# A change to a kernel

A Trainium2 kernel in raw Bass. Each change is traced through the code before it is run; then its result is given, and at the end why.

## The inputs

From the reference program:

~~~python
D_MODEL = 1024
BATCH = 1
SEQ = 512
DEPTH = 1
N_META = 16
N_HEADS = 8
HEAD_DIM = 128
ATTN_WIDTH = N_HEADS * HEAD_DIM
N_IDX_HEADS = 8
IDX_DIM = 64
TOPK_MAX = 256
CONV_WIDTH = D_MODEL
CONV_K = 3
D_FF = ((8 * D_MODEL // 3 + 255) // 256) * 256
Q_BLOCK = 128
EPS = 1e-6
IDX_SCALE = (N_IDX_HEADS ** -0.5) * (IDX_DIM ** -0.5)
_PROJ_SIZES = [ATTN_WIDTH, ATTN_WIDTH, ATTN_WIDTH,
               N_IDX_HEADS * IDX_DIM, IDX_DIM, N_IDX_HEADS,
               CONV_WIDTH, CONV_WIDTH, CONV_WIDTH,
               D_MODEL, D_MODEL]
PROJ_WIDTH = int(sum(_PROJ_SIZES))
PROJ_SPLITS = [int(s) for s in np.cumsum(_PROJ_SIZES)[:-1]]
CHUNK = 64
MIX = D_MODEL
W_LRU = MIX // 2
LRU_BLOCKS = 8
LRU_BW = W_LRU // LRU_BLOCKS
LRU_C = 8.0
CONV_A = 4
SB_HEADS = 4
SB_DH = MIX // 4 // SB_HEADS
SB_W = SB_HEADS * SB_DH
DF_HEADS = 4
DF_DV = MIX // 4 // DF_HEADS
DF_DQK = DF_DV // 2
DF_W = DF_HEADS * DF_DV
D_FF_2 = ((8 * D_MODEL // 3 + 255) // 256) * 256
CONV_FF = 3
def setup_inputs(seed=0):
    out = dict(first_inputs(seed))
    for name, value in second_inputs(seed + 1).items():
        if name != "x":
            out[name + "_2"] = value
    return out
def setup_inputs(seed=0):
    import zlib
    import numpy as np
    out = dict(_drawn_inputs(seed))
    spreads = {}
    factors = {'norm_ffn_g': 3.501,
     'norm1_g_2': 3.212,
     'conv_a_b_2': 8.476,
     'b_rgate_2': 35.903,
     'b_igate_2': 33.338,
     'lam_k1_2': 8.0,
     'subln_g_2': 28.665,
     'norm2_g_2': 11.413,
     'conv_ff_b_2': 23.593,
     'final_g_2': 22.953}
    for name, (base, spread) in spreads.items():
        noise = np.random.default_rng([zlib.crc32(name.encode()), seed]).standard_normal(out[name].shape)
        drawn = base * np.exp(spread * noise) if base else spread * noise
        out[name] = __import__('jax').numpy.asarray(drawn.astype(out[name].dtype))
    for name, factor in factors.items():
        out[name] = (out[name] * factor).astype(out[name].dtype)
    return out
~~~

## The kernel

This version passes the check below. Parts that the changes do not touch are left out, as marked.

~~~python
from contextlib import ExitStack
import numpy as np
import concourse.bass as bass
from concourse import mybir
F32 = mybir.dt.float32
F32R = mybir.dt.float32r
I32 = mybir.dt.int32
ALU = mybir.AluOpType
ACT = mybir.ActivationFunctionType
AX = mybir.AxisListType
P = 128
D = 1024
KC = D // P
T = 512
META = 16
N = T + META
WIDE = 576
HALF = N // 2
CONV_AT = META - 4
CONV_HALF = (N - CONV_AT) // 2
# ... lines 21 to 23 left out
IDX_HEADS, IDX_DIM = 8, 64
TOPK = min(256, N // 4)
# ... lines 26 to 32 left out
FFC = FF // P
# ... lines 34 to 41 left out
TAKEN = -3e38
SENTINEL = 3e38
# ... lines 44 to 67 left out
DF_UNITS = [(2 * c + h, b) for c in range(2) for b in range(QB) for h in range(2)]
# ... lines 69 to 73 left out
EXT = [META + P * (b + 1) for b in range(QB)]
# ... lines 75 to 80 left out
def two_blocks(nc, x, meta_tokens, norm_mix_g, w_in, w_attn_out, conv_w, w_conv_out, w_out, norm_ffn_g, w_gate,
# ... lines 82 to 84 left out
    with ExitStack() as ctx:
# ... lines 86 to 88 left out
        def region(nbytes):
            at = top[0]
            top[0] += (nbytes + 63) // 64 * 64
            return [at, top[0]]
# ... lines 93 to 108 left out
        ones = solo("ones", [P, P])
# ... lines 110 to 113 left out
        VEC = solo("VEC", [P, 3, P])
# ... lines 115 to 121 left out
        RS = solo("RS", [P, 2])
        RINV = solo("RINV", [P, 4])
        small = solo("small", [P, 128])
# ... lines 125 to 128 left out
        r_b = region(4 * (HEADS * N + 5 * D))
        b0 = r_b[0]
        KT = place(r_b, "KT", [P, HEADS, N])
# ... lines 132 to 134 left out
        XM = place(rb2, "XM", [META, D])
# ... lines 136 to 153 left out
        r_x = region(4 * KC * N)
# ... lines 155 to 161 left out
        r_u = region(4 * KC * N)
        u0 = r_u[0]
        U = place(r_u, "U", [P, KC, N])
# ... lines 165 to 172 left out
        KI = place(rg2, "KI", [P, N])
        WIT = place(rg2, "WIT", [P, N])
# ... lines 175 to 178 left out
        r_s = region(4 * QB * (PADS + N))
        s0 = r_s[0]
        S = place(r_s, "S", [P, QB, PADS + N])
# ... lines 182 to 184 left out
        BIAS = place(rs3, "BIAS", [P, 2, T])
# ... lines 186 to 190 left out
        DG = place(r_t, "DG", [P, N])
        SQM = place(r_t, "SQM", [META, D])
        TM = place(r_t, "TM", [P, KC, META])
        rt2 = again(r_t, t0)
        RL = place(rt2, "RL", [P, 2, N])
        VTT = place(rt2, "VTT", [P, 2, N])
        rt3 = again(r_t, t0)
        LT = place(rt3, "LT", [P, 2, N])
# ... lines 199 to 222 left out
        r_a = region(2 * 4 * KC * N)
        a0 = r_a[0]
        X_AT = r_a[1] - 2 * 4 * KC * WIDE + 4 * (WIDE - N)
        assert (X_AT + 4 * META) % 256 == 0 and X_AT >= t0 + 4 * 10 * T
        r_operand = [X_AT, r_a[1] + 4 * (WIDE - N)]
# ... lines 228 to 233 left out
        assert top[0] + 4 * (WIDE - N) <= nc.sbuf_usable_end, top
        PS = ctx.enter_context(nc.psum_tensor("PS", [P, 8, BANK], F32))
# ... lines 236 to 246 left out
        DF_S = PS[:, 4:8, :]
# ... lines 248 to 267 left out
        mix_normed, mix_turned = sem("mix_normed"), sem("mix_turned")
        meta_gained, meta_normed = sem("meta_gained"), sem("meta_normed")
# ... lines 270 to 310 left out
        df_qk, df_max, df_exp, df_p, df_turned, df_pt, df_pv, df_o = (
            sem(n) for n in ("df_qk", "df_max", "df_exp", "df_p", "df_turned", "df_pt", "df_pv", "df_o"))
# ... lines 313 to 325 left out
        EARLY, RSTD_META, RSTD_MIX = PS[:, 3, :], PS[:, 1, 0:META], PS[:, 3, :]
        META_NORMED = PS[:, 1, META:META + P].rearrange("p (k m) -> p k m", m=META)
# ... lines 328 to 331 left out
        def cols(ap, w):
            return ap.rearrange("p (a n) -> p a n", a=2) if w == N else ap
        def halves(kc=KC):
            return range(kc // 2), range(kc // 2, kc)
        def conv_cols(c):
            return U[:, bass.ds(c, 1), CONV_AT:N].rearrange("p o (a n) -> p (o a) n", a=2)
# ... lines 338 to 347 left out
        def _(sp):
# ... lines 349 to 363 left out
            def rows(at, tile, src, n):
                sp.dma_start(VR[at:at + n, tile, :], src).then_inc(vec_loaded, 16)
            def flat(v):
                return v.rearrange("o (c p) -> (o c) p", p=P)
            for at, v in ((V_FFN, norm_ffn_g), (V_N1, norm1_g), (V_CAB, conv_a_b), (V_BR, b_rgate),
                          (V_BI, b_igate), (V_LAM, lru_lambda), (V_N2, norm2_g)):
                rows(at, 0, flat(v), v.shape[1] // P)
            for at, v in ((V_FIN, norm_final_g), (V_FIN2, final_g)):
                rows(at, 0, v.rearrange("(c p) -> c p", p=P), KC)
# ... lines 373 to 440 left out
        def _(pool):
            pool.memset(ident[:], 0.0).then_inc(const_step, 1)
            pool.memset(ones[:], 1.0).then_inc(const_step, 1)
# ... lines 444 to 485 left out
        def _(pe):
            mm = nc.tensor.matmul
# ... lines 488 to 491 left out
            def panel(name, i, at, rhs, ready, wide=0, rows=P, kc=KC, ks=None, owner=None, fresh=False):
# ... lines 493 to 495 left out
                if ks[0] == 0:
                    pe.wait_ge(w_ready, at + (FIRST[name] + 1))
                    who = owner or OWNER[name]
                    if owner is None:
                        back = 3 if name in FOUR_DEEP and not fresh else 1
                        pe.wait_ge(freed[who], at + (LETGO[name][who] - back))
                parts = [(WH, rh), (WL, rh), (WH, rl)]
                last = None
                for k in ks:
                    for n, (w, a) in enumerate(parts):
                        if ready is not None and n == 0 and k == kc - 1:
                            pe.wait_ge(a_hi if ready[0] is a_lo else b_hi, ready[1] + k + 1)
                        elif ready is not None and (n == 0 or n == 2 and k == kc - 1):
                            pe.wait_ge(ready[0], ready[1] + k + 1)
                        st, sp_ = k == 0 and n == 0, k == kc - 1 and n == 2
                        if wide:
                            for h in range(2):
                                into = PX if name == "ki" else PJ[:, s]
                                last = mm(into[0:rows, h, 0:wide], w[:, w_at, k, 0:rows], a[:, k, h * wide:(h + 1) * wide], start=st, stop=sp_)
                        else:
                            last = mm(bank_of(name, i)[0:rows], w[:, w_at, k, 0:rows], a[:, k, :], start=st, stop=sp_)
# ... lines 517 to 529 left out
            def stage(name, rhs, ready, late=0, sums=None, then=None, together=False, head=None, kc=KC, **kw):
# ... lines 531 to 564 left out
                    for j in range(SLOTS):
                        if first == 0 and j == 1:
                            entered(name)
                        panel(name, first + j, first + j, rhs, ready, kc=kc, fresh=fresh and first == 0 and j < 2, **kw)
                elif turns:
                    assert not fresh or first
                    with pe.Fori(0, turns) as i:
                        for j in range(SLOTS):
                            if first == 0 and j == 1:
                                entered(name)
                            panel(name, j, i * SLOTS + (first + j), rhs, ready, kc=kc, **kw)
            def late_sum(name):
                pe.wait_ge(ss_added[name], KC + 2)
                mm(PX[:, 0, 0:T], ones[:], SS[:], start=True, stop=True).then_inc(ss_summed[name], 1)
            a_wide = (XH[:, :, 0:N], XL[:, :, 0:N])
            a_x = (XH[:, :, META:N], XL[:, :, META:N])
            a_conv = (XH[:, :, CONV_AT:N], XL[:, :, CONV_AT:N])
            a_t = (AH[:, :, :], AL[:, :, :])
            b_t = (BH[:, :, :], BL[:, :, :])
            mix = (a_lo, A_USE["mix"])
            pe.wait_ge(consts_ready, 5)
            pe.wait_ge(meta_loaded, 16)
            for k in range(KC):
                nc.tensor.transpose(EARLY[:, k * META:(k + 1) * META], XM[:, k * P:(k + 1) * P], ident[0:META, 0:META])
            nc.tensor.transpose(EYE, ident[:], ident[:])
            for k in range(KC):
                if k == 2:
                    pe.wait_ge(gain_loaded, 16)
                    nc.tensor.transpose(EARLY[:, P:P + KC], VR[V_MIX:V_MIX + KC, 0, :], ident[0:KC, 0:KC]).then_inc(gain_turned, 1)
                if k % (KC // 2) == 0:
                    pe.wait_ge(x_loaded[k // (KC // 2)], 16)
                if k >= 6:
                    pe.wait_ge(h0_ready, k - 5)
                if k == KC - 1:
                    pe.wait_ge(gain_ready, 1)
                    pe.wait_ge(dg_act, 2)
                    pe.wait_ge(dg_dve, 3)
                    mm(RSTD_META, ones[0:META, :], DG[0:META, T:N], start=True, stop=True)
                    mm(RSTD_MIX, ones[:], DG[:, 0:T], start=True, stop=True).then_inc(mix_turned, 1)
                for t in range(QB):
                    last = nc.tensor.transpose(ROWS_T[k][:, t * P:(t + 1) * P], XR[:, t, k * P:(k + 1) * P], ident[:])
                last.then_inc(xt_done, 1)
            pe.wait_ge(h0_ready, 4)
            for n in range(KEPT_BUSY):
                nc.tensor.transpose(UNREAD, ident[:], ident[:])
            def first_keys(k):
                panel("ki", 0, 0, a_wide, mix, wide=HALF, rows=IDX_DIM + IDX_HEADS, ks=[k])
            def first_queries(c, k):
                panel("qi", c, c, a_x, mix, ks=[k], owner="here")
            pe.wait_ge(h0_ready, 4)
            pe.wait_ge(meta_lo, 1)
            first_keys(0)
            first_keys(1)
            pe.wait_ge(h0_ready, KC)
            first_queries(0, 0)
            first_queries(0, 1)
            for k in (2, 3):
                first_keys(k)
                first_queries(0, k)
            for k in range(4):
                first_queries(1, k)
            for k in range(4, KC):
                first_keys(k)
                first_queries(0, k)
            for k in range(4, KC):
                first_queries(1, k)
            for p in (2, 3):
                panel("qi", p, p, a_x, mix)
            pe.wait_ge(vec_loaded, 16 * 14)
            for t, rows in enumerate((V_ROWS, 88, 88)):
                last = nc.tensor.transpose(PB7[:, t * P:t * P + rows], VR[0:rows, t, :], ident[0:rows, 0:rows])
            last.then_inc(vec_done, 1)
            pe.wait_ge(freed["act"], LETGO["qi"]["act"])
            for b in range(QB):
                last = nc.tensor.transpose(PB6[:, b * 8:b * 8 + 8], WIT[64:72, META + b * P:META + (b + 1) * P], ident[64:72, 64:72])
            last.then_inc(wq_done, 1)
            def index_product(n):
# ... lines 642 to 647 left out
                last = mm(dst[:, 0:min(EXT[b], BANK)], lhs, KI[r:r + 64, 0:min(EXT[b], BANK)], start=True, stop=True)
                if EXT[b] > BANK:
                    last = mm(dst[:, BANK:EXT[b]], lhs, KI[r:r + 64, BANK:EXT[b]], start=True, stop=True)
# ... lines 651 to 666 left out
            def v_turn(par, c):
# ... lines 668 to 671 left out
                nc.tensor.transpose(PX[0:META, 1, 0:P], VTT[:, par, T:N], ident[:]).then_inc(v_turned, 1)
# ... lines 673 to 682 left out
            def qk(i, r, u):
# ... lines 684 to 687 left out
                last = mm(PX[:, 0, 0:min(EXT[b], BANK)], QS[:, u % 2], head[:, 0:min(EXT[b], BANK)], start=True, stop=True)
                if EXT[b] > BANK:
                    last = mm(PX[:, 1, 0:EXT[b] - BANK], QS[:, u % 2], head[:, BANK:EXT[b]], start=True, stop=True)
                last.then_inc(qk_done, 1)
            def turn_p(i, r, u):
# ... lines 693 to 697 left out
                nc.tensor.transpose(TAIL_P[0:META, 0:P], LT[:, u % 2, (b + 1) * P:EXT[b]], ident[:]).then_inc(p_turned, 1)
            def pv(i, r, u):
                j, b = units[u]
                at = bass.ds(i * (4 * P) + (2 * r + j) * P, P)
                pe.wait_ge(pt_ready, i * (2 * NU) + (r * NU + u + 2))
                pe.wait_ge(ys_ready, i * (2 * NU) + (r * NU + u + 1))
                for t in range(b + 1):
                    mm(PB7[:, 0:P], PT[:, u % 2, t * P:(t + 1) * P], V[:, t, at], start=t == 0, stop=False)
                mm(PB7[:, 0:P], PT[:, u % 2, 4 * P:5 * P], V[:, b + 1, at],
# ... lines 707 to 740 left out
            def between_sums():
                pe.wait_ge(ss_added["n1"], KC + 2)
                mm(PX[:, 0, 0:T], ones[:], SS[:], start=True, stop=True)
                mm(PX[:, 1, 0:T], ones[:], SSB[:], start=True, stop=True).then_inc(ss_summed["n1"], 1)
# ... lines 745 to 747 left out
            for c in range(COUNT["dqk"]):
# ... lines 749 to 752 left out
                for g in range(2):
                    mm(RGATE[g], WR[:, g, c, :], XC[:, c, :], start=True, stop=True).then_inc(rg_done, 1)
# ... lines 755 to 761 left out
            def sb_logits(c):
# ... lines 763 to 769 left out
                for i in SB_SEGS:
                    for h in range(2):
                        r = 64 * h
                        last = mm(SB_SET[h][:, SBO[i]:SBO[i] + SBW[i]], SQK[r:r + 64, 2 + c, i * P:(i + 1) * P], SQK[r:r + 64, c, i * P:T],
# ... lines 774 to 776 left out
            def sb_tails(n):
                pe.wait_ge(sb_soft, n + 1)
                for i in SB_SEGS:
                    for j in range(i, QB):
                        last = mm(SB_SET[n % 2][:, SBO[i] + (j - i) * P:SBO[i] + SBW[i]], tri[:] if j == i else nones[:],
                                  SBX[:, n % 2, SBO[j]:SBO[j] + SBW[j]], start=False, stop=True, skip_group_check=True)
                last.then_inc(tail_done, 1)
            def sb_out(c):
                pe.wait_ge(sb_w, 2 * c + 2)
                for i in range(QB):
                    for h in range(2):
                        r, n = 64 * h, 2 * c + h
                        last = mm(SB_SET[h][r:r + 64, i * P:T], V2[:, i, n * 64:(n + 1) * 64], SBX[:, h, SBO[i]:SBO[i] + SBW[i]],
# ... lines 790 to 792 left out
            def df_scores(d):
# ... lines 794 to 799 left out
                for m in range(4):
                    r = 32 * m
                    last = mm(DF_S[:, m, 0:(b + 1) * P], DQK[r:r + 32, n // 2, b * P:(b + 1) * P], DQK[r:r + 32, 2 + n // 2, 0:(b + 1) * P],
# ... lines 803 to 816 left out
            def df_out(u):
                n, b = DF_UNITS[u]
                pe.wait_ge(df_pt, u + 1)
                for t in range(b + 1):
                    last = mm(DF_T[u % 2][:, 0:64], PT2[:, u % 2, t * P:(t + 1) * P], V2[:, t, 256 + n * 64:256 + (n + 1) * 64],
# ... lines 822 to 856 left out
            def last_rows(j, b, k):
# ... lines 858 to 860 left out
                for n, (w, a) in enumerate(((WH, AH), (WH, AL), (WL, AH))):
                    last = mm(WO2_BANKS[b], w[:, s, 4 * k + b, :], a[:, M2_KC + k, :], start=k == 0 and n == 0, stop=k == 1 and n == 2)
# ... lines 863 to 901 left out
            def totals(squares, first):
                for b in range(QB):
                    last = mm(TOTALS[:, b:b + 1], squares[:, b * P:(b + 1) * P], ones[:, 0:1], start=first and b == 0, stop=not first,
# ... lines 905 to 918 left out
            for b in range(1, QB):
                if b == QB - 1:
                    pe.wait_ge(rt_ready["fin2"], 1)
                turn_rows(b, range(KC)).then_inc(out_turned, 1)
        @block.scalar
        def _(act):
            go = nc.scalar.activation
            for e, credit in ((freed["act"], CREDIT), (v_ready, 1), (pt_ready, 1), (y_ready, 1)):
                act.sem_inc(e, credit)
            act.dma_start(XM[:], meta_tokens).then_inc(meta_loaded, 16)
            act.dma_start(VR[V_MIX:V_MIX + KC, 0, :], norm_mix_g.rearrange("o (c p) -> (o c) p", p=P)).then_inc(gain_loaded, 16)
            act.wait_ge(const_step, 8)
            go(small[:, 127:128], eps_t[:], ACT.Sqrt)
            act.wait_ge(meta_loaded, 16)
            act.wait_ge(sums_cleared, 1)
            go(SQM[:], XM[:], ACT.Square, accum_out=small[0:META, 68:69]).then_inc(sq_act, 1)
            def residual_rows(k):
                act.wait_ge(xt_done, k + 1)
                go(H0[:, k], ROWS_T[k], ACT.Copy).then_inc(h0_ready, 1)
            def high(k):
                act.wait_ge(mix_normed, k + 1)
                go(XH[:, k, META:N], NORMED[k % 2], ACT.Copy).then_inc(a_hi, 1)
            for h in range(2):
                act.wait_ge(x_loaded[h], 16)
                for t in range(2):
                    go(SQX[:, h, t], XR[:, t, h * T:(h + 1) * T], ACT.Square, accum_out=small[:, 64 + 5 * h + t:65 + 5 * h + t]).then_inc(sq_act, 1)
                if h == 0:
                    act.wait_ge(gain_turned, 1)
                    go(VEC[:, 0, V_MIX:V_MIX + KC], EARLY[:, P:P + KC], ACT.Copy).then_inc(gain_ready, 1)
                    residual_rows(0)
            act.wait_ge(sq_total, 1)
            go(small[:, 79:84], small[:, 74:79], ACT.Sqrt, bias=eps_t[:], scale=1.0 / D).then_inc(root_ready, 1)
            residual_rows(1)
            act.wait_ge(rstd_mix, 1)
            for t in range(2, QB):
                go(DG[:, t * P:(t + 1) * P], ident[:], ACT.Copy, scale=small[:, 84 + t:85 + t]).then_inc(dg_act, 1)
            for k in range(2, 6):
                residual_rows(k)
            act.wait_ge(meta_normed, 1)
            go(XH[:, :, 0:META], META_NORMED, ACT.Copy).then_inc(meta_hi, 1)
            high(0)
            residual_rows(6)
            high(1)
            residual_rows(7)
            for k in range(2, KC):
                high(k)
            act.wait_ge(h0_ready, KC)
            act.dma_start(h_scratch, H0[:]).then_inc(h_stored, 16)
            def slot_of(name, i):
                return (FIRST[name] + i) % 2
            def after(name, at):
                act.wait_ge(panel_done, at + (FIRST[name] + 1))
            after("ki", 0)
            go(cols(KI[0:64, :], N), PX[0:64, :, 0:HALF], ACT.Copy).then_inc(ki_ready, 1)
            go(cols(WIT[64:72, :], N), PX[64:72, :, 0:HALF], ACT.Copy).then_inc(freed["act"], 1)
            act.wait_ge(ki_ready, 1)
            act.dma_start(KI[64:128, :], KI[0:64, :]).then_inc(ki_twin, 16)
            def copies(name, dst, wide=False):
                with act.Fori(0, COUNT[name] // 2) as i:
                    for j in range(2):
                        s = slot_of(name, j)
                        after(name, i * 2 + j)
                        if wide:
                            go(cols(dst(i * 2 + j), N), PJ[:, s, :, 0:HALF], ACT.Copy).then_inc(freed["act"], 1)
                        else:
                            go(dst(i * 2 + j), PJ[:, s, 0, :], ACT.Copy).then_inc(freed["act"], 1)
            copies("qi", lambda c: pick(QI, c))
            act.wait_ge(vec_done, 1)
            go(VEC[:, 0, KC:V_ROWS], PB7[:, KC:V_ROWS], ACT.Copy)
            for t in (1, 2):
                last = go(VEC[:, t, 0:4 * FFC], PB7[:, t * P:t * P + 4 * FFC], ACT.Copy)
            last.then_inc(vec_ready, 1)
            per_half = QB * IDX_HEADS // (2 * COUNT["q"])
            for h in range(2 * COUNT["q"]):
                for n in range(h * per_half, (h + 1) * per_half):
                    E = EXT[n // IDX_HEADS]
                    act.wait_ge(idx_done, n + 1)
                    if n >= 2:
                        act.wait_ge(score_step, n - 1)
                    go(RL[:, n % 2, 0:E], INDEX_BANKS[n % 2][:, 0:E], ACT.Relu).then_inc(relu_done, 1)
# ... lines 999 to 1002 left out
            def v_copy(par, c):
                after("v", c)
                go(cols(VTT[:, par, :], N), PJ[:, slot_of("v", par), :, 0:HALF], ACT.Copy).then_inc(freed["act"], 1)
            def v_values(c):
                act.wait_ge(v_turned, c + 1)
                at = bass.ds(c * P, P)
                go(V[:, 0:4, at], PX[:, 0, :].rearrange("p (t d) -> p t d", t=4), ACT.Copy)
                go(V[0:META, 4, at], PX[0:META, 1, 0:P], ACT.Copy).then_inc(v_ready, 1)
# ... lines 1011 to 1021 left out
            go(small[:, 4:8], small[:, 0:4], ACT.Exp, scale=-1.0).then_inc(cl_exp, 1)
# ... lines 1023 to 1032 left out
            def gate_turns(i, last=False):
                def stage_q(u):
# ... lines 1035 to 1038 left out
                    go(QS[:, u % 2], QT[:, bass.ds(i * 2 + j, 1), b * P:(b + 1) * P].rearrange("p o n -> p (o n)"),
                       ACT.Copy, scale=ATT_SCALE).then_inc(qs_ready, 1)
                stage_q(0)
                stage_q(1)
                for s in range(NU + 4):
                    j = s // 2
                    if s % 2 == 1 and j < 6 and j % 3 != 0:
                        act.wait_ge(panel_done, i * 6 + (FIRST["gates"] + j + 1))
                        go(pick(GA if j % 3 == 1 else GB, i * 2 + j // 3), PJ[:, slot_of("gates", j), 0, :],
                           ACT.Tanh, scale=0.5).then_inc(freed["act"], 1)
# ... lines 1049 to 1054 left out
                    if 0 <= s - 1 < NU:
# ... lines 1056 to 1059 left out
                        go(PT[0:META, u % 2, 4 * P:5 * P], TAIL_P[0:META, 0:P], ACT.Copy).then_inc(pt_ready, 1)
                    if s < NU:
                        b = units[s][1]
                        act.wait_ge(max_ready, i * NU + (s + 1))
                        go(LT[:, s % 2, 0:EXT[b]], LT[:, s % 2, 0:EXT[b]], ACT.Exp, bias=NMX[:, s % 2:s % 2 + 1],
                           accum_out=RS[:, s % 2:s % 2 + 1]).then_inc(exp_done, 1)
                    if s + 2 < NU:
                        stage_q(s + 2)
                    if last and s in (NU, NU + 1):
                        act.wait_ge(qk_done, HEADS * QB)
                        act.wait_ge(freed["dve"], LETGO["co"]["dve"])
                        for k in halves()[s - NU]:
                            go(AH[:, k], U[:, k, META:N], ACT.Copy).then_inc(a_hi, 1)
# ... lines 1073 to 1088 left out
            def feed(norm_name, stage_name, gain, dst, hi, per=1):
                with act.Fori(0, KC // 2) as i:
                    for j in range(2):
# ... lines 1092 to 1094 left out
                        elif j == 0:
                            act.wait_ge(freed["dve"], i + (LETGO[stage_name]["dve"] + 1))
                        if dst is not None:
                            act.sem_inc(act_seen, 1)
                            go(pick(dst, c), pick(H, c), ACT.Identity, bias=zero_t[:], scale=VEC[:, 0, bass.ds(c + gain, 1)]).then_inc(hi, 1)
# ... lines 1100 to 1102 left out
            def root(name):
                act.wait_ge(ss_summed[name], 1)
                go(ROOT[:], PX[:, 0, 0:T], ACT.Sqrt, bias=eps_t[:], scale=1.0 / D).then_inc(rt_ready[name], 1)
            feed("ffn", "wo", V_FFN, BH, b_hi)
            root("ffn")
            for g, (c0, n) in enumerate(GROUPS):
                name = f"gu{g}"
                with act.Fori(0, n // 2) as i:
                    for j in range(2):
                        q = i * 2 + j
                        act.wait_ge(gate_scaled, q + (c0 + 1))
                        go(SG[:, j], T1[:, j], ACT.Tanh, scale=0.5).then_inc(tanh_ready, 1)
# ... lines 1115 to 1117 left out
            with act.Fori(0, KC // 2) as i:
                for j in range(2):
# ... lines 1120 to 1122 left out
                    go(pick(BH, c), pick(H, c), ACT.Identity, bias=zero_t[:], scale=GF1[:, bass.ds(c, 1)]).then_inc(b_hi, 1)
# ... lines 1124 to 1126 left out
                    go(SQB[:, j], pick(H, c), ACT.Square, scale=VEC[:, 0, bass.ds(c + V_FIN, 1)]).then_inc(sq_ready["n1"], 1)
            act.wait_ge(fin_ms, 1)
            go(ROOT[:], R[:], ACT.Sqrt, bias=eps2_t[:], scale=1.0 / D).then_inc(rt_ready["n1"], 1)
            go(RF[:], PX[:, 0, 0:T], ACT.Sqrt, bias=eps_t[:], scale=1.0 / D).then_inc(rt_ready["n1"], 1)
# ... lines 1131 to 1134 left out
            def df_exp_of(u):
                E = (DF_UNITS[u][1] + 1) * P
                act.wait_ge(df_max, u + 1)
                for m in range(2):
                    at = 2 * (u % 4) + m
                    l = L[u // 2 % 2][:, u % 2, m, 0:E]
                    go(l, l, ACT.Exp, bias=small[:, 48 + at:49 + at], accum_out=small[:, 56 + at:57 + at]).then_inc(df_exp, 1)
            def df_turned_copy(u):
                E = (DF_UNITS[u][1] + 1) * P
                act.wait_ge(df_turned, u + 1)
                go(PT2[:, u % 2, 0:E], DF_T[u % 2][:, 0:E], ACT.Copy).then_inc(df_pt, 1)
            def df_result(u):
# ... lines 1147 to 1149 left out
                go(OSQ[:, u % 2], DF_T[u % 2][:, 0:64], ACT.Square, scale=r1, accum_out=small[:, 64 + 4 * b + n:65 + 4 * b + n]).then_inc(oc_sq, 1)
                go(OC[:, b, n * 64:(n + 1) * 64], DF_T[u % 2][:, 0:64], ACT.Identity, bias=zero_t[:], scale=r1).then_inc(df_o, 1)
            for c in range(4):
                act.wait_ge(freed["dve"], LETGO["xa"]["dve"] + c + 1)
                go(XC[:, c], XA[:, c, 3:T + 3], ACT.Identity, bias=VEC[:, 0, V_CAB + c:V_CAB + c + 1],
                   scale=VEC[:, 0, V_CAW + 12 + c:V_CAW + 13 + c]).then_inc(xc_base, 1)
            def decays(c):
                act.wait_ge(rg_done, 2 * c + 1)
                go(RP[:, c], RGATE[0], ACT.Tanh, bias=small[:, 24 + c:25 + c], scale=0.5).then_inc(rg_tanh, 1)
                act.wait_ge(rg_done, 2 * c + 2)
                go(IP[:, c], RGATE[1], ACT.Tanh, bias=small[:, 28 + c:29 + c], scale=0.5).then_inc(rg_tanh, 1)
                act.wait_ge(rg_tanh, 2 * c + 2)
                go(TH[:, c], RP[:, c], ACT.Tanh, bias=small[:, 20 + c:21 + c], scale=small[:, 20 + c:21 + c]).then_inc(lru_a, 1)
                act.wait_ge(lru_a, 3 * c + 1)
                go(RP[:, c], RP[:, c], ACT.Exp, bias=small[:, 16 + c:17 + c], scale=small[:, 16 + c:17 + c]).then_inc(lru_a, 1)
# ... lines 1165 to 1168 left out
            def gelu_square(h):
                act.wait_ge(freed["dve"], LETGO["ya"]["dve"] + 2 * h + 2)
                go(GY[:, 2 * h:2 * h + 2], YA[:, 2 * h:2 * h + 2], ACT.Square, scale=GELU_ROOT).then_inc(gelu_sq, 1)
# ... lines 1172 to 1174 left out
            go(TH[:], TH[:], ACT.Sqrt, scale=0.25).then_inc(lru_root, 1)
            def sb_decline(n):
# ... lines 1177 to 1182 left out
                go(x, x, ACT.Exp, scale=-1.0).then_inc(act_step, 1)
            def sb_log(n):
                x = SBX[:, n % 2]
                act.wait_ge(act_step, 2 * n + 2)
                go(x, x, ACT.Ln, bias=ones[:, 0:1]).then_inc(sb_ln, 1)
# ... lines 1188 to 1198 left out
            for d in range(1, DF_PAIRS + 1):
# ... lines 1200 to 1212 left out
                if d in (5, 7):
                    h = d // 2 - 2
                    act.wait_ge(gelu_in, h + 1)
                    go(GY[:, 2 * h:2 * h + 2], GY[:, 2 * h:2 * h + 2], ACT.Tanh, scale=GELU_C).then_inc(gelu_t, 1)
            act.wait_ge(oc_sq, len(DF_UNITS))
            go(small[:, 80:96], small[:, 64:80], ACT.Sqrt, bias=eps_t[:], scale=1.0 / 64).then_inc(oc_root, 1)
            act.wait_ge(outa_ready, 1)
            go(AH[:, 0:4], XC[:], ACT.Copy).then_inc(a_hi, 1)
            for c in range(2):
                act.wait_ge(oc_turned, c + 1)
                go(AH[:, 4 + c], OC_TURN[c], ACT.Identity, bias=zero_t[:], scale=GSUB[:]).then_inc(a_hi, 1)
# ... lines 1224 to 1232 left out
            for o in range(KC):
# ... lines 1234 to 1237 left out
                go(BH[:, o], H[:, o], ACT.Identity, bias=zero_t[:], scale=VEC[:, 0, V_N2 + o:V_N2 + o + 1]).then_inc(b_hi, 1)
# ... lines 1239 to 1241 left out
            for g, (c0, n) in enumerate(GROUPS):
                name = f"gv{g}"
                with act.Fori(0, n // 2) as i:
                    for j in range(2):
                        q = i * 2 + j
                        for m in range(2):
                            act.wait_ge(freed["dve"], i * 4 + (LETGO[name]["dve"] + 2 * j + m + 1))
                            act.sem_inc(act_seen, 1)
                            go(T1[:, 2 * j + m], SCALED[2 * j + m], ACT.Identity,
                               bias=VEC[:, 2, bass.ds(q + (2 * FFC + FFC * m + c0), 1)],
                               scale=VEC[:, 2, bass.ds(q + (FFC * m + c0), 1)]).then_inc(conv_base, 1)
                            if m == 0:
                                act.wait_ge(taps_done, i * 4 + (2 * c0 + 2 * j + 1))
                                go(SCALED[2 * j], T1[:, 2 * j], ACT.Tanh, scale=0.5).then_inc(tanh_ready, 1)
# ... lines 1256 to 1261 left out
            go(small[:, 112:116], TOTALS, ACT.Sqrt, bias=eps_t[:], scale=1.0 / D).then_inc(rt_ready["fin2"], 1)
            act.wait_ge(rstd_ready["fin2"], 1)
            for b in range(QB):
                act.wait_ge(out_turned, b + 1)
                go(OUT[:, b, 0:T], OUT_BANKS[b][:, 0], ACT.Copy, scale=small[:, 116 + b:117 + b]).then_inc(out_ready, 1)
        @block.vector
        def _(dve):
            ts, tt, stt = nc.vector.tensor_scalar, nc.vector.tensor_tensor, nc.vector.scalar_tensor_tensor
            for e, credit in ((freed["dve"], CREDIT), (logits_ready, 1), (ys_ready, 1)):
                dve.sem_inc(e, credit)
            steps = [0]
            def step(ins):
                ins.then_inc(dve_step, 1)
                steps[0] += 1
            def settled():
                dve.wait_ge(dve_step, steps[0])
            dve.wait_ge(consts_ready, 5)
            step(nc.vector.tensor_copy(DIST[:], DISTI[:]))
            settled()
            step(stt(out=DIST[:], in0=DIST[:], scalar=-1.0, in1=DIST[:], op0=ALU.mult, op1=ALU.max))
            step(nc.vector.memset(small[:, 64:74], 0.0))
            settled()
            dve.sem_inc(sums_cleared, 1)
            for h in range(2):
                dve.wait_ge(x_loaded[h], 16)
                for t in range(2, QB):
                    x_t = XR[:, t, h * T:(h + 1) * T]
                    stt(out=SQX[:, h, t], in0=x_t, scalar=1.0, in1=x_t, op0=ALU.mult, op1=ALU.mult,
                        accum_out=small[:, 64 + 5 * h + t:65 + 5 * h + t]).then_inc(sq_dve, 1)
                if h == 0:
                    dve.wait_ge(gain_ready, 1)
                    tt(TM[:], EARLY[:, 0:P].rearrange("p (k m) -> p k m", m=META),
                       VEC[:, 0, V_MIX:V_MIX + KC].unsqueeze(2).to_broadcast([P, KC, META]), ALU.mult).then_inc(meta_gained, 1)
            dve.wait_ge(sq_act, 5)
            dve.wait_ge(sq_dve, 4)
            tt(small[:, 74:79], small[:, 64:69], small[:, 69:74], ALU.add).then_inc(sq_total, 1)
            dve.wait_ge(root_ready, 1)
            nc.vector.reciprocal(small[:, 84:89], small[:, 79:84]).then_inc(rstd_mix, 1)
            dve.wait_ge(rstd_mix, 1)
            ts(DG[0:META, T:N], EYE[0:META, 0:META], small[0:META, 88:89], None, ALU.mult).then_inc(dg_dve, 1)
            for t in range(2):
                ts(DG[:, t * P:(t + 1) * P], EYE, small[:, 84 + t:85 + t], None, ALU.mult).then_inc(dg_dve, 1)
            dve.wait_ge(mix_turned, 1)
            dve.wait_ge(meta_gained, 1)
            tt(META_NORMED, TM[:], RSTD_META.unsqueeze(1).to_broadcast([P, KC, META]), ALU.mult).then_inc(meta_normed, 1)
            for k in range(KC + 1):
                if k < KC:
                    dve.wait_ge(h0_ready, max(k + 1, min(5 + k, 6)))
                    if k >= 2:
                        dve.wait_ge(a_lo, A_USE["mix"] + k - 1)
                    stt(out=NORMED[k % 2], in0=H0[:, k], scalar=VEC[:, 0, V_MIX + k:V_MIX + k + 1], in1=RSTD_MIX,
                        op0=ALU.mult, op1=ALU.mult).then_inc(mix_normed, 1)
                if k == 0:
                    dve.wait_ge(meta_hi, 1)
                    tt(XL[:, :, 0:META], META_NORMED, XH[:, :, 0:META].bitcast(F32), ALU.subtract).then_inc(meta_lo, 1)
                else:
                    dve.wait_ge(a_hi, A_USE["mix"] + k)
                    tt(XL[:, k - 1, META:N], NORMED[(k - 1) % 2], XH[:, k - 1, META:N].bitcast(F32), ALU.subtract).then_inc(a_lo, 1)
            def slot_of(name, i):
                return (FIRST[name] + i) % 2
            def after(name, at):
                dve.wait_ge(panel_done, at + (FIRST[name] + 1))
            dve.wait_ge(wq_done, 1)
            ts(WQ[:].rearrange("p b h -> p (b h)"), PB6[:, 0:QB * IDX_HEADS], IDX_SCALE, None, ALU.mult).then_inc(wq_ready, 1)
            dve.wait_ge(wq_ready, 1)
            for b in range(QB):
                sc = S[:, b, PADS:PADS + EXT[b]]
                for h in range(IDX_HEADS):
                    n = b * IDX_HEADS + h
                    dve.wait_ge(relu_done, n + 1)
                    if h == 0:
                        ts(sc, RL[:, n % 2, 0:EXT[b]], WQ[:, b, h:h + 1], None, ALU.mult).then_inc(score_step, 1)
                    else:
                        dve.wait_ge(score_step, n)
                        stt(out=sc, in0=RL[:, n % 2, 0:EXT[b]], scalar=WQ[:, b, h:h + 1], in1=sc,
                            op0=ALU.mult, op1=ALU.add).then_inc(score_step, 1)
            dve.wait_ge(score_step, QB * IDX_HEADS)
            for b in range(QB):
                own = S[:, b, PADS + EXT[b] - P:PADS + EXT[b]]
                tt(own, own, hide[:], ALU.add).then_inc(topk_step, 1)
                nc.vector.memset(S[:, b, 0:PADS], SENTINEL).then_inc(topk_step, 1)
            for b in range(QB):
                base = 2 * QB + b * 2 * ROUNDS
                row = S[:, b, 0:PADS + EXT[b]]
                with dve.Fori(0, ROUNDS) as i:
                    dve.wait_ge(topk_step, i * 2 + base)
                    dve.sem_inc(dve_seen, 1)
                    nc.vector.max(MX8[:], row).then_inc(topk_step, 1)
                    dve.wait_ge(topk_step, i * 2 + (base + 1))
                    dve.sem_inc(dve_seen, 1)
                    nc.vector.match_replace(row, MX8[:], row, TAKEN).then_inc(topk_step, 1)
            dve.wait_ge(topk_step, 2 * QB * (1 + ROUNDS // 1))
            for b in range(QB):
                m = S[:, b, PADS:PADS + EXT[b]]
# ... lines 1356 to 1368 left out
            nc.vector.tensor_reduce(small[:, 40:42], LAMV[:, 0:4:2, :], AX.X, ALU.add).then_inc(lam_sum, 1)
            dve.wait_ge(cl_exp, 1)
            e, q, z, z2 = small[:, 4:8], small[:, 8:12], small[:, 32:36], small[:, 36:40]
            step(ts(q, e, 2.0, None, ALU.add))
# ... lines 1373 to 1380 left out
            for m in (13, 11, 9, 7, 5, 3):
                settled()
                step(stt(out=q, in0=q, scalar=1.0 / m, in1=z2, op0=ALU.add, op1=ALU.mult))
            settled()
            step(stt(out=q, in0=q, scalar=1.0, in1=z, op0=ALU.add, op1=ALU.mult))
            step(ts(small[:, 12:16], lam, -1.0, 0.0, ALU.mult, ALU.max))
            settled()
            step(stt(out=q, in0=q, scalar=2.0, in1=small[:, 12:16], op0=ALU.mult, op1=ALU.add))
# ... lines 1389 to 1401 left out
            def conv(i, j, first=False):
# ... lines 1403 to 1405 left out
                def seen(t):
                    return U[:, bass.ds(c, 1), META - 2 + t:N - 2 + t].rearrange("p o n -> p (o n)")
# ... lines 1408 to 1410 left out
                for t in (1, 0):
                    dve.wait_ge(conv_step, i * 6 + (3 * j + 2 - t))
                    stt(out=CT[:, j], in0=seen(t), scalar=tap(t), in1=CT[:, j], op0=ALU.mult, op1=ALU.add).then_inc(conv_step, 1)
# ... lines 1414 to 1428 left out
            def gate_turns(i, last=False):
                for s in range(NU + 2):
                    if s in (1, 7):
# ... lines 1432 to 1434 left out
                        tt(U[:, bass.ds(i * 2 + j, 1), META:N].rearrange("p o n -> p (o n)"), CT[:, j],
# ... lines 1436 to 1445 left out
                    if s < NU:
                        b = units[s][1]
                        dve.wait_ge(qk_done, i * NU + (s + 1))
                        tt(LT[:, s % 2, 0:EXT[b]], PX_flat[:, 0:EXT[b]], S[:, b, PADS:PADS + EXT[b]], ALU.add).then_inc(logits_ready, 1)
                        dve.wait_ge(logits_ready, i * NU + (s + 2))
                        nc.vector.tensor_reduce(NMX[:, s % 2:s % 2 + 1], LT[:, s % 2, 0:EXT[b]], AX.X, ALU.max, negate=True).then_inc(max_ready, 1)
# ... lines 1452 to 1459 left out
            for k in range(KC):
                dve.wait_ge(a_hi, A_USE["conv"] + k + 1)
                tt(AL[:, k], U[:, k, META:N], AH[:, k].bitcast(F32), ALU.subtract).then_inc(a_lo, 1)
# ... lines 1463 to 1468 left out
            with dve.Fori(0, 2) as i:
                for j in range(4):
                    after("co", i * 4 + j)
                    g = pick(GB, i * 4 + j)
                    stt(out=g, in0=g, scalar=1.0, in1=bank_of("co", j), op0=ALU.add, op1=ALU.mult).then_inc(freed["dve"], 1)
            with dve.Fori(0, 2) as i:
                for j in range(4):
# ... lines 1476 to 1478 left out
                    stt(out=ga, in0=ga, scalar=1.0, in1=bank_of("ao", j), op0=ALU.add, op1=ALU.mult).then_inc(freed["dve"], 1)
                    dve.wait_ge(freed["dve"], c + (LETGO["ao"]["dve"] + 1))
                    tt(gb, ga, gb, ALU.add).then_inc(mixed_ready, 1)
# ... lines 1482 to 1487 left out
            def feed(norm_name, c, j, gain, hi_dst, lo_dst, hi, lo, use):
# ... lines 1489 to 1493 left out
                tt(SS[:], SS[:], SQT[:, j], ALU.add).then_inc(ss_added[norm_name], 1)
            def residual(name, scale, to=None):
                if to:
                    begin(to[0])
                with dve.Fori(0, COUNT[name] // 4) as i:
                    for j in range(4):
                        after(name, i * 4 + j)
                        h = pick(H, i * 4 + j)
                        stt(out=h, in0=bank_of(name, j), scalar=scale, in1=h, op0=ALU.mult, op1=ALU.add).then_inc(freed["dve"], 1)
# ... lines 1503 to 1511 left out
            for g, (c0, n) in enumerate(GROUPS):
                name = f"gu{g}"
                with dve.Fori(0, n // 2) as i:
                    for j in range(2):
# ... lines 1516 to 1524 left out
                        stt(out=T1[:, j], in0=SG[:, j], scalar=1.0, in1=T1[:, j], op0=ALU.add, op1=ALU.mult).then_inc(silu_ready, 1)
# ... lines 1526 to 1536 left out
            nc.vector.memset(PB6, 0.0).then_inc(ss_added["n1"], 1)
            for c in range(KC):
                after("dn2", c)
                h = H[:, c]
                stt(out=h, in0=bank_of("dn2", c), scalar=0.5, in1=h, op0=ALU.mult, op1=ALU.add).then_inc(freed["dve"], 1)
                dve.wait_ge(b_hi, c + (B_USE["n1"] + 1))
                stt(out=BL[:, c], in0=h, scalar=GF1[:, c:c + 1], in1=BH[:, c].bitcast(F32),
                    op0=ALU.mult, op1=ALU.subtract).then_inc(b_lo, 1)
                dve.wait_ge(sq_ready["n1"], c + 1)
                dve.wait_ge(ss_added["n1"], c + 2)
                tt(PB7 if c < KC - 1 else SSB[:], PB7, SQB[:, c % 2], ALU.add)
                tt(PB6 if c < KC - 1 else SS[:], PB6, SQT[:, c % 2], ALU.add).then_inc(ss_added["n1"], 1)
            dve.wait_ge(ss_summed["n1"], 1)
            step(ts(R[:], PX[:, 0, 0:T], EPS, None, ALU.mult))
            settled()
            tt(R[:], R[:], PX[:, 1, 0:T], ALU.add).then_inc(fin_ms, 1)
            dve.wait_ge(rt_ready["n1"], 1)
            nc.vector.reciprocal(R[:], ROOT[:]).then_inc(rstd_ready["n1"], 1)
            dve.wait_ge(rstd_ready["n1"], 1)
            def scaled(name, c, dst):
                after(name, c)
                tt(dst, bank_of(name, c), R[:], ALU.mult).then_inc(freed["dve"], 1)
            def df_bias(c):
                for h in range(2):
                    step(ts(BIAS[:, h], DIST[:], -SLOPES[2 * c + h], None, ALU.mult))
                settled()
                for h in range(2):
                    step(nc.vector.memset(BIAS[0:64, h, T - 64:T], HIDDEN))
                settled()
            def df_logits(u):
                n, b = DF_UNITS[u]
                E = (b + 1) * P
                at, h = 48 + 2 * (u % 4), u % 2
                l = L[u // 2 % 2][:, h, :, 0:E]
                dve.wait_ge(df_qk, u // 2 + 1)
                stt(out=l, in0=DF_S[:, 2 * h:2 * h + 2, 0:E], scalar=DF_SCALE, in1=BIAS[:, h, T - E:T].unsqueeze(1).to_broadcast([P, 2, E]),
                    op0=ALU.mult, op1=ALU.add).then_inc(df_lt, 1)
                dve.wait_ge(df_lt, u + 1)
                nc.vector.tensor_reduce(small[:, at:at + 2], l, AX.X, ALU.max, negate=True).then_inc(df_max, 1)
            def df_combine(v):
                E = (DF_UNITS[v][1] + 1) * P
                at = 2 * (v % 4)
                l = L[v // 2 % 2]
                l1, l2 = l[:, v % 2, 0, 0:E], l[:, v % 2, 1, 0:E]
                s1 = small[:, 56 + at:57 + at]
                r2, ratio = small[:, 121 + at:122 + at], small[:, v % 4:v % 4 + 1]
                dve.wait_ge(df_exp, 2 * v + 2)
                if v >= 4:
                    dve.wait_ge(df_o, v - 3)
                step(nc.vector.reciprocal(small[:, 120 + at:122 + at], small[:, 56 + at:58 + at]))
                settled()
                step(ts(ratio, r2, small[:, 44:45], s1, ALU.mult, ALU.mult))
                settled()
                stt(out=l1, in0=l2, scalar=ratio, in1=l1, op0=ALU.mult, op1=ALU.add).then_inc(df_p, 1)
            def conv_a(c):
                def tap(t):
                    return VEC[:, 0, V_CAW + 4 * t + c:V_CAW + 4 * t + c + 1]
                dve.wait_ge(xc_base, c + 1)
                for t in (2, 1, 0):
                    ins = stt(out=XC[:, c], in0=XA[:, c, t:T + t], scalar=tap(t), in1=XC[:, c], op0=ALU.mult, op1=ALU.add)
                    if t:
                        step(ins)
                        settled()
                    else:
                        ins.then_inc(xc_ready, 1)
            def gelu_inner(h):
                y, g = YA[:, 2 * h:2 * h + 2], GY[:, 2 * h:2 * h + 2]
                dve.wait_ge(gelu_sq, h + 1)
                stt(out=g, in0=g, scalar=1.0, in1=y, op0=ALU.add, op1=ALU.mult).then_inc(gelu_in, 1)
            def decay(c):
                dve.wait_ge(lru_a, 3 * c + 3)
                stt(out=TH[:, c], in0=A2[:, c % 2], scalar=1.0, in1=TH[:, c], op0=ALU.add, op1=ALU.mult).then_inc(lru_q, 1)
                step(stt(out=IP[:, c], in0=IP[:, c], scalar=1.0, in1=XC[:, c], op0=ALU.add, op1=ALU.mult))
            def rescale(c):
                step(stt(out=H[:, c], in0=H[:, c], scalar=VEC[:, 0, V_FIN + c:V_FIN + c + 1], in1=RF[:], op0=ALU.mult, op1=ALU.mult))
            def scan(c):
                step(nc.vector.tensor_tensor_scan(XC[:, c], RP[:, c], IP[:, c], 0.0, ALU.mult, ALU.add))
            def sb_mask(n):
# ... lines 1615 to 1617 left out
                tt(own, own, unseen[:].unsqueeze(1).to_broadcast([P, 3, P]), ALU.add).then_inc(z_masked, 1)
                tt(PS[:, b + 1, 3 * P:4 * P], PS[:, b + 1, 3 * P:4 * P], unseen[:], ALU.add).then_inc(z_masked, 1)
            def sb_softplus(n):
                x = SBX[:, n % 2]
                dve.wait_ge(sb_ln, n + 1)
                stt(out=x, in0=SB_SET[n % 2], scalar=0.0, in1=x, op0=ALU.max, op1=ALU.add).then_inc(sb_soft, 1)
# ... lines 1624 to 1653 left out
            def beside(i):
# ... lines 1655 to 1657 left out
                elif name == "sv":
# ... lines 1659 to 1683 left out
            step(stt(out=GY[:], in0=GY[:], scalar=1.0, in1=YA[:], op0=ALU.add, op1=ALU.mult))
# ... lines 1685 to 1692 left out
            for c in range(2):
                oc = OC[:, :, c * P:(c + 1) * P].rearrange("p b (n d) -> p b n d", n=2)
                tt(oc, oc, rstd[:, :, 2 * c:2 * c + 2].unsqueeze(3).to_broadcast([P, QB, 2, 64]), ALU.mult).then_inc(oc_ready, 1)
# ... lines 1696 to 1703 left out
            def mixed_rows(i):
                after("wo2a", i)
                tt(H[:, i], bank_of("wo2a", i), H[:, i], ALU.add).then_inc(freed["dve"], 1)
# ... lines 1707 to 1720 left out
            def last_residual(o):
# ... lines 1722 to 1725 left out
                tt(H[:, o], WO2_BANKS[o % 4], H[:, o], ALU.add).then_inc(wo2_free if o < 6 else freed["dve"], 1)
# ... lines 1727 to 1735 left out
            for o in range(1, KC):
                dve.wait_ge(sq_ready["n2"], o + 1)
                dve.wait_ge(ss_added["n2"], o + 2)
                tt(SUM_SQUARES if o < KC - 1 else SS[:], SUM_SQUARES, SQ8[:, o], ALU.add).then_inc(ss_added["n2"], 1)
            late_scale("n2")
            for g, (c0, n) in enumerate(GROUPS):
                name = f"gv{g}"
                with dve.Fori(0, n // 2) as i:
                    for j in range(2):
# ... lines 1745 to 1749 left out
                        def earlier_taps(m):
                            dve.wait_ge(conv_base, i * 4 + (2 * c0 + 2 * j + m + 1))
                            stt(out=t1[:, m, 1:T], in0=us[m][:, 0:T - 1], scalar=VEC[:, 1, bass.ds(q + (2 * FFC + FFC * m + c0), 1)],
                                in1=t1[:, m, 1:T], op0=ALU.mult, op1=ALU.add).then_inc(conv_step, 1)
                            dve.wait_ge(conv_step, i * 4 + (24 + 2 * c0 + 2 * j + m + 1))
                            stt(out=t1[:, m, 2:T], in0=us[m][:, 0:T - 2], scalar=VEC[:, 1, bass.ds(q + (FFC * m + c0), 1)],
                                in1=t1[:, m, 2:T], op0=ALU.mult, op1=ALU.add).then_inc(taps_done, 1)
# ... lines 1757 to 1766 left out
                        stt(out=us[0], in0=us[0], scalar=1.0, in1=t1[:, 0], op0=ALU.add, op1=ALU.mult).then_inc(silu_ready, 1)
# ... lines 1768 to 1776 left out
            for c in range(KC):
                after("ed2", c)
                stt(out=H[:, c], in0=bank_of("ed2", c), scalar=0.5, in1=H[:, c], op0=ALU.mult, op1=ALU.add).then_inc(freed["dve"], 1)
                dve.wait_ge(freed["dve"], LETGO["ed2"]["dve"] + c + 1)
                ts(HG[:, c], H[:, c], VEC[:, 0, V_FIN2 + c:V_FIN2 + c + 1], None, ALU.mult).then_inc(hg_ready, 1)
                if c < KC - 1:
                    dve.wait_ge(sq_ready["fin2"], c + 1)
                    dve.wait_ge(ss_added["fin2"], c + 2)
                    tt(SS[:], SS[:], SQT[:, c % 2], ALU.add).then_inc(ss_added["fin2"], 1)
# ... lines 1786 to 1808 left out
~~~

## The check

Each version is built for the chip and then run in the instruction-level simulator with its race detector on. The run must end, and the outputs must be finite and agree with the reference within bounds. A version can fail by a data race, a semaphore race, a deadlock, NaN or inf, wrong values, a read of memory that it has not written, or a refusal by the build. The simulator fills memory that was never written with NaN and refuses most reads of bytes that still belong to an earlier tile.

## Change 1, to the kernel above

~~~diff
--- before.py
+++ after.py
@@ -1572,7 +1572,8 @@
                 stt(out=l, in0=DF_S[:, 2 * h:2 * h + 2, 0:E], scalar=DF_SCALE, in1=BIAS[:, h, T - E:T].unsqueeze(1).to_broadcast([P, 2, E]),
                     op0=ALU.mult, op1=ALU.add).then_inc(df_lt, 1)
                 dve.wait_ge(df_lt, u + 1)
-                nc.vector.tensor_reduce(small[:, at:at + 2], l, AX.X, ALU.max, negate=True).then_inc(df_max, 1)
+                for m in range(2):
+                    nc.vector.tensor_tensor_reduce(l[:, m], DF_S[:, 2 * h + m, 0:E], BIAS[:, h, T - E:T], op0=ALU.add, op1=ALU.max, scale=1.0, scalar=-3e38, accum_out=small[:, at + m:at + m + 1]).then_inc(df_max, 1)
             def df_combine(v):
                 E = (DF_UNITS[v][1] + 1) * P
                 at = 2 * (v % 4)
~~~

### Trace

1. The diff has one hunk, in `df_logits(u)`. The single `tensor_reduce(small[:, at:at + 2], l, AX.X, ALU.max, negate=True)` becomes two `tensor_tensor_reduce` calls, m = 0 and 1. Each reads `DF_S[:, 2 * h + m, 0:E]` (PSUM bank 4 + 2h + m) and `BIAS[:, h, T - E:T]`, writes `l[:, m]` and one column of `small`, and increments `df_max` by 1.

2. Shapes and operands. For u = 0, `DF_UNITS[0]` is (0, 0), so E = 128, at = 48, h = 0. `l` is [P, 2, 128], `l[:, m]` is [P, 128], and the PSUM slice and the BIAS slice are each [P, 128]. For u = 3, `DF_UNITS[3]` is (1, 1), so E = 256, at = 54, h = 1, and the banks are 6 and 7. The middle unit u = 8 is (2, 0), with E = 128. The last, u = 15, is (3, 3), with E = 512, at = 54 and a full bank. VectorE may read one tensor from PSUM, and the other is in SBUF. The Trainium skill's PSUM page limits such an instruction to at most one PSUM tensor input, and this one keeps that limit. The output is in SBUF, so no operand place is illegal. Whether the builder offers this name with these keywords cannot be settled from the printed lines.

3. Is the second write of `l` ordered after the first? The preceding `stt` increments `df_lt`, and `dve.wait_ge(df_lt, u + 1)` stands before the new loop. One increment per unit gives 1 at u = 0 and 16 at u = 15, so the stt has completed. That write-after-write is closed by this wait.

4. Count `df_max`. Before, unit u left it at u + 1. Now unit u leaves it at 2u + 2: after u = 0 it is 2, after u = 8 it is 18, after u = 15 it is 32. The printed consumer is `act.wait_ge(df_max, u + 1)` in `df_exp_of`, which is unchanged. For u = 0 it passes at 1, when only the m = 0 instruction has completed.

5. What does ScalarE then touch? The loop `for m in range(2)` runs `go(l, l, ACT.Exp, bias=small[:, 48 + at:49 + at], ...)` with no further wait between m = 0 and m = 1. Its local `at` is 2 * (u % 4) + m. At u = 0, m = 0 it uses column 48 and `l[:, 0]`, both finished. At m = 1 it reads column 49 and reads and writes `L[0][:, 0, 1, 0:128]`. The second reduction on VectorE writes exactly those bytes, and its increment takes `df_max` to 2, which nobody waits for at u = 0. Could the m = 0 Exp delay be an order? It is only time on another engine, no semaphore. The accesses are unordered.

6. Later units. At u = 1 the wait is for 2, which unit 0 alone supplies. Exp for unit 1 can then start before VectorE has formed unit 1's logits in `L[0][:, 1]` at all. At u = 8 the wait is 9, reached by the first reduction of unit 4. The slack widens with u, so both `l` and the bias columns of `small` are exposed.

7. PSUM side. The old reduction read only `l`, so `DF_S` was released by the `df_lt` increment of the stt. The new instructions read banks 4 + 2h + m after that increment. The wait in `df_scores` is in left-out lines, so whether TensorE may refill those banks too early stays undecided here.

8. Values. The old logits carried `scalar=DF_SCALE`; the new call overwrites `l` with unscaled DF_S + BIAS through `scale=1.0`. The old column held the negated max; the new one has no negation, so a plain max would enter Exp as a positive bias, giving exp(l + max) in place of exp(l - max). The softmax ratio cancels the bias, but not the lost scale, and large exponents could overflow. So results would be wrong, possibly inf, even with perfect ordering.

9. Ranking. The df_max surplus is met at unit 0, in code where the second reduction and the second Exp share bytes with no semaphore between them; the race detector looks at ordering and should report it before any output comparison. All increments of `df_max` come from one engine, so this is memory left unordered rather than increments competing. The wrong scale and sign are met only at values. A builder refusal of the new call remains a smaller possibility. The forecast is a data race on `l` and `small`.

Verdict before the run: it fails with a data race (chance of passing: 2 in 100).

### Result

The version produced NaN or inf.

~~~text
NonfiniteError: dt.float32@L0_87_set:[[2048, 128], [1, 128]]_acted has 8944 nonfinite elements, 54.58984375%
~~~

## Trying a fix

Step 8 found the fault: unscaled logits and an un-negated maximum overflow Exp. The message's `[[2048, 128], [1, 128]]` is a 128-column, b = 0 Exp result in L; 8944 of its 16384 elements are nonfinite, 54.59 %. Steps 4 to 7 require one completion per unit and no late PSUM read.

~~~diff
--- before.py
+++ after.py
@@ -1574,5 +1574,7 @@
                 dve.wait_ge(df_lt, u + 1)
                 for m in range(2):
-                    nc.vector.tensor_tensor_reduce(l[:, m], DF_S[:, 2 * h + m, 0:E], BIAS[:, h, T - E:T], op0=ALU.add, op1=ALU.max, scale=1.0, scalar=-3e38, accum_out=small[:, at + m:at + m + 1]).then_inc(df_max, 1)
+                    step(nc.vector.tensor_tensor_reduce(l[:, m], l[:, m], l[:, m], op0=ALU.max, op1=ALU.max, scale=1.0, scalar=-3e38, accum_out=small[:, at + m:at + m + 1]))
+                settled()
+                ts(small[:, at:at + 2], small[:, at:at + 2], -1.0, None, ALU.mult).then_inc(df_max, 1)
             def df_combine(v):
                 E = (DF_UNITS[v][1] + 1) * P
~~~

The maximum of a logit with itself leaves the scaled `l` unchanged, the fused reduction gives its maximum, and `ts` negates both columns after `settled()`. `df_max` again reaches u + 1 only when everything is complete, and PSUM is no longer read after `df_lt`. The risks are the builder's handling of this operator pair and a left-out consumer that counts `dve_step`; both look smaller than the faults removed. Chance of passing: 80 in 100.

The patched version was refused by the build.

~~~text
AssertionError: tensor_tensor_reduce: (op0=max, op1=max) has no custom-DVE op; supported combos are [('add', 'add'), ('add', 'max'), ('add', 'min'), ('mult', 'add'), ('mult', 'max'), ('subtract', 'max')]
  line 1809, in kernel: two_blocks(nc, *args)
  line 1267, in two_blocks: @block.vector
  line 1654, in _: df_logits(0)
  line 1576, in df_logits: step(nc.vector.tensor_tensor_reduce(l[:, m], l[:, m], l[:, m], op0=ALU.max, op1=ALU.max, scale=1.0, scalar=-3e38, accum_out=small[:, at + m:at + m + 1]))
~~~

### A second try, on top of the first

The run shows that the first patch fell short: its cause was not tested, because the build refused the instruction. The message names `(op0=max, op1=max)` as having no custom-DVE op, at `df_logits(0)`, the first unit. That pair came from the first patch, which used `max(l, l)` only to keep `l` unchanged. The change's own pair `('add', 'max')` is in the supported list. A repair with that pair can supply a useful addition. The `stt` forms scale * DF_S + BIAS, so it splits cleanly: `ts` puts scale * DF_S in `l`, and the fused instruction adds `BIAS[:, h, T - E:T]` and takes the maximum. A plain return to the change's operands would add BIAS twice or lose `DF_SCALE`. Reading `l` also keeps PSUM untouched after `df_lt`. The negation and single `df_max` increment stay.

~~~diff
--- before.py
+++ after.py
@@ -1570,9 +1570,8 @@
                 l = L[u // 2 % 2][:, h, :, 0:E]
                 dve.wait_ge(df_qk, u // 2 + 1)
-                stt(out=l, in0=DF_S[:, 2 * h:2 * h + 2, 0:E], scalar=DF_SCALE, in1=BIAS[:, h, T - E:T].unsqueeze(1).to_broadcast([P, 2, E]),
-                    op0=ALU.mult, op1=ALU.add).then_inc(df_lt, 1)
+                ts(l, DF_S[:, 2 * h:2 * h + 2, 0:E], DF_SCALE, None, ALU.mult).then_inc(df_lt, 1)
                 dve.wait_ge(df_lt, u + 1)
                 for m in range(2):
-                    step(nc.vector.tensor_tensor_reduce(l[:, m], l[:, m], l[:, m], op0=ALU.max, op1=ALU.max, scale=1.0, scalar=-3e38, accum_out=small[:, at + m:at + m + 1]))
+                    step(nc.vector.tensor_tensor_reduce(l[:, m], l[:, m], BIAS[:, h, T - E:T], op0=ALU.add, op1=ALU.max, scale=1.0, scalar=-3e38, accum_out=small[:, at + m:at + m + 1]))
                 settled()
                 ts(small[:, at:at + 2], small[:, at:at + 2], -1.0, None, ALU.mult).then_inc(df_max, 1)
~~~

The pair, the shapes and the BIAS operand already built in the failing version, so the refusal should go. Each logit is again DF_SCALE * DF_S + BIAS, the bias column is its negated maximum, and `settled()` finishes both before `df_max` rises. BIAS is now read after `df_lt`, but before later vector work by that wait. A left-out count of `dve_step` or the in-place fused form are the remaining risks. Chance of passing: 85 in 100.

The patched version passed the check.

The pass confirms the repaired sign, scale and `df_max` count together, none of them alone; the patched version was not run on a chip. It cures the fault and keeps a fused add and maximum, but gives up the fused read of `DF_S`. Step 7 left that late PSUM read undecided, so "require" in the first try overstates it. "would add BIAS twice or lose `DF_SCALE`": the change's own operands lose only the scale; BIAS doubles if `l` already holds it.

## Why change 1 failed

The bias of the Exp has to keep the exponentials finite; with minus the maximum of the same scaled logits that the Exp reads, every exponent is at most 0. The rule is arithmetic in the code, and the `stt` with `scalar=DF_SCALE` and the reduction with `negate=True` kept it before the change. The second rule is the count: `act.wait_ge(df_max, u + 1)` allows one increment per unit, given after both columns are complete. The fp32 overflow would harm a chip too (not run on a chip).

The trace in hindsight. Step 9 went wrong. It ranked the race first because "the race detector looks at ordering and should report it before any output comparison". That compared the race with the final comparison alone, not with a check on the Exp's own result. In unit 0 the m = 0 Exp reads a finished column 48 and a finished `l[:, 0]`; the m = 1 Exp reaches the bytes of the second reduction only afterwards. If the report is of that first Exp, as is likely, the overflow is met one Exp before the first unordered access that the trace names.

Step 9 also held that the wrong scale and sign "are met only at values"; the run met them as nonfinite elements in an Exp result. Step 8 had named the missing negation, the lost scale and "possibly inf"; its cancelling of the bias in the softmax ratio holds while the exponentials are finite, and it named the overflow beside it. The counts in steps 4 to 6 are right. The `df_max` surplus is a second fault that no run reported, and the patched version does not have it.

To carry over. When a change replaces the reduction that feeds an Exp bias, check sign and scale first, and order the faults by the first consuming instruction: an overflow in an ordered Exp can be reported before a race that only the next Exp meets.
